# A change to a kernel

A Trainium2 kernel in raw Bass. Each change is traced through the code before it is run; then its result is given, and at the end why.

## The inputs

From the reference program:

~~~python
D_MODEL = 2048
BATCH = 1
SEQ = 256
DEPTH = 2
CHUNK = 64
D_MIX = D_MODEL
N_MIXERS = 4
GROUP_W = D_MIX // N_MIXERS
LRU_HEADS = 4
LRU_BLOCK = GROUP_W // LRU_HEADS
LRU_CONV = 4
LRU_C = 8.0
SCONV_W = 3
GLA_HEADS = 4
GLA_DK = GROUP_W // (2 * GLA_HEADS)
GLA_DV = GROUP_W // GLA_HEADS
GLA_RANK = 16
GLA_TAU = 16.0
ATT_HEADS = 4
ATT_HD = GROUP_W // ATT_HEADS
ATT_PREV_CHUNKS = 8
ATT_BAND = ATT_PREV_CHUNKS + 1
REL_CLIP = 256
N_GROUPS = 4
EXPERTS_PER_GROUP = 4
N_EXPERTS = N_GROUPS * EXPERTS_PER_GROUP
TOP_K = 2
D_EXPERT = D_MODEL // 4
LN_EPS = 1e-5
RMS_EPS = 1e-6
DN_ALPHA = (2 * DEPTH) ** 0.25
DN_BETA = (8 * DEPTH) ** -0.25
IN_SPLITS = (GROUP_W, GROUP_W,
             GROUP_W, GROUP_W, GROUP_W,
             GLA_HEADS * GLA_DK, GLA_HEADS * GLA_DK, GROUP_W, GROUP_W, GLA_RANK,
             GROUP_W, GROUP_W, GROUP_W)
D_IN = sum(IN_SPLITS)
SPLIT_POINTS = tuple(int(p) for p in np.cumsum(IN_SPLITS)[:-1])
~~~

The reference program's inputs, by name, type and shape:

~~~text
x: float32 [1, 256, 2048]
ln0_g: float32 [2048]
ln0_b: float32 [2048]
w_in: float32 [2, 2048, 5648]
conv_a_w: float32 [2, 4, 512]
conv_a_b: float32 [2, 512]
lru_wa: float32 [2, 4, 128, 128]
lru_ba: float32 [2, 512]
lru_wx: float32 [2, 4, 128, 128]
lru_bx: float32 [2, 512]
lru_lam: float32 [2, 512]
conv_b_w: float32 [2, 3, 512]
gla_wa2: float32 [2, 16, 256]
gla_ba2: float32 [2, 256]
gla_norm_w: float32 [2, 512]
att_rel_bias: float32 [2, 4, 513]
w_out: float32 [2, 2048, 2048]
ln1_g: float32 [2, 2048]
ln1_b: float32 [2, 2048]
w_rg: float32 [2, 2048, 4]
b_rg: float32 [2, 4]
w_re: float32 [2, 2048, 16]
b_re: float32 [2, 16]
w_gate: float32 [2, 16, 2048, 512]
w_up: float32 [2, 16, 2048, 512]
w_down: float32 [2, 16, 512, 2048]
ln2_g: float32 [2, 2048]
ln2_b: float32 [2, 2048]
~~~

## The kernel

This version passes the check below. Parts that the changes do not touch are left out, as marked.

~~~python
from contextlib import ExitStack
import itertools
import numpy as np
import concourse.bass as bass
from concourse import mybir
F32 = mybir.dt.float32
F32R = mybir.dt.float32r
I32 = mybir.dt.int32
U32 = mybir.dt.uint32
ALU = mybir.AluOpType
ACT = mybir.ActivationFunctionType
AX = mybir.AxisListType
P = 128
BLK = 32
KB = 256
BIG = 3.0e38
NEG = -1.0e30
W_IN = [("cqk", 2560), ("ax", 0), ("cv", 3072), ("dq", 4112), ("dk", 4624), ("cg", 3584), ("dv", 5136),
        ("ag", 512), ("bc", 1536), ("bh", 2048), ("bb", 1024)]
TOKEN_MAJOR = ("cv", "dv")
C_A = 4096
RANK = 16
MIX_K = (8, 0, 12, 4)
ROWS = {"conv_a_w": (0, 16), "conv_a_b": (16, 4), "lru_ba": (20, 4), "lru_bx": (24, 4), "lru_lam": (28, 4),
        "conv_b_w": (32, 12), "gla_ba2": (44, 2), "gla_norm_w": (46, 4)}
NROWS = 50
class Signal:
    def __init__(self, sem, per_layer):
        self.sem, self.per_layer = sem, per_layer
    def at(self, layer, k):
        return layer * self.per_layer + k
def trunk(nc, x, ln0_g, ln0_b, w_in, conv_a_w, conv_a_b, lru_wa, lru_ba, lru_wx, lru_bx, lru_lam, conv_b_w,
          gla_wa2, gla_ba2, gla_norm_w, att_rel_bias, w_out, ln1_g, ln1_b, w_rg, b_rg, w_re, b_re,
          w_gate, w_up, w_down, ln2_g, ln2_b, out):
    _, T, D = x.shape
    L, E = w_gate.shape[0], w_gate.shape[1]
    F = w_gate.shape[3]
    KD = D // P
    KF = F // P
    NT = T // P
    CH = 64
    HEADS = 4
    G = w_rg.shape[2]
    NR = G + E
    NB_MAX = 2 * T // BLK + E
    N_IN = len(W_IN)
    N_OUT = D // 512
    NQ = 4 * (N_IN + N_OUT)
    UNITS = 6
    AHEAD = 3
    SLOTS = 9
    PER_E = 6
    FIXED = 2
    assert NQ % UNITS == 0 and T == 256 and D == 2048 and F == 512
    ALPHA = float((2 * L) ** 0.25)
    LN_EPS, RMS_EPS = 1e-5, 1e-6
    LRU_C, TAU = 8.0, 16.0
    ctx = ExitStack()
    with ctx:
        def sb(name, shape, dt=F32):
            return ctx.enter_context(nc.sbuf_tensor(name, shape, dt))
        def semaphore(name):
            return ctx.enter_context(nc.semaphore(name))
        def signal(name, per_layer):
            return Signal(semaphore(name), per_layer)
        h = sb("h", [P, NT, D])
        room_at = (nc.sbuf_base + 31) // 32 * 32
        room = sb("room", [P, 184 * KB])
        ring_at, arena_at = room_at, room_at + 96 * 1024
        SLOT_KIB = (64, 80, 112, 0, 16, 128, 32, 48, 96)
        def part(name, shape, at):
            return nc.alloc_sbuf_tensor_at(name, shape, F32R, offset=at)
        def area(kib, words):
            return room[:, (96 + kib) * KB:(96 + kib) * KB + words]
        def unit(kib):
            return area(kib, 1024)
        def late(kib, words):
            return room[:, (64 + kib) * KB:(64 + kib) * KB + words]
        def blocks(ap, n):
            return ap.rearrange("p (b t) -> p b t", b=n)
        hT_hi = part("hT_hi", [P, KD, T], arena_at)
        hT_lo = part("hT_lo", [P, KD, T], arena_at + 16 * 1024)
        w_hi = [part(f"w_hi_{i}", [P, 4, 512], at) for i, at in enumerate(
            (arena_at + 32 * 1024, arena_at + 40 * 1024, ring_at + 48 * 1024, ring_at + 56 * 1024))]
        w_lo = [part(f"w_lo_{i}", [P, 4, 512], ring_at + 8 * 1024 * i) for i in range(UNITS)]
# ... lines 86 to 89 left out
        c_qk, a_qT, b_c = unit(48), unit(48), unit(48)
        c_aT, c_wa2 = area(52, T), area(53, 256)
        c_wca = area(54, KD * 32).rearrange("p (k r) -> p k r", k=KD)
        c_sq, b_p = unit(52), unit(52)
        a_PT = blocks(area(52, HEADS * 384), HEADS)
        c_bcum, c_t1 = area(56, 512), area(58, 512)
        c_rs, b_cv = unit(56), unit(56)
        c_qd, c_ki, c_ke = area(60, 512), area(62, 512), area(64, 512)
        r_g, a_H = unit(60), area(62, 1024)
        r_x, a_kT, b_h = unit(66), unit(66), unit(66)
        r_w = area(70, 1024).rearrange("p (m h j) -> p m h j", m=2, h=HEADS)
        r_d = unit(70)
        c_keT = area(74, 512).rearrange("p (t c) -> p t c", t=NT)
        c_scT = blocks(unit(76), 8)
        a_P = blocks(area(74, HEADS * 384), HEADS)
        c_v, c_g = unit(80), unit(80)
        c_state = area(84, 3 * 256).rearrange("p (n b v) -> p n b v", n=3, b=2)
        a_v = unit(84)
        mix_at = {8: (80, 84), 0: (70, 74), 12: (0, 4), 4: (8, 12)}
        mix_hi = {k: part(f"mix_hi_{k}", [P, 4, T], arena_at + a * 1024) for k, (a, _) in mix_at.items()}
        mix_lo = {k: part(f"mix_lo_{k}", [P, 4, T], arena_at + b * 1024) for k, (_, b) in mix_at.items()}
        gb = area(48, 2 * D).rearrange("p (m n) -> p m n", m=2)
        wr = area(64, KD * 32).rearrange("p (k n) -> p k n", k=KD)
        hT_r = area(66, KD * T).rearrange("p (k t) -> p k t", k=KD)
        wb = area(66, KD * 32).rearrange("p (k n) -> p k n", k=KD)
        wb_sum = area(68, 32)
        lgp = area(82, T)
        h_k = area(66, NT * D).rearrange("p (t k q) -> p t k q", t=NT, k=KD)
        xrow, xe, yraw = area(64, 512), area(85, 512), area(48, 512)
        place, place_2 = area(50, T), area(51, T)
        place_l, place_l2 = area(56, T), area(57, T)
        rows = area(52, 4 * T).rearrange("p (r t) -> p r t", r=4)
        wide = area(74, D)
        hmid, sgate, hmT = area(82, P), area(82, 2 * P)[:, P:2 * P], area(87, 2 * P)[:, P:2 * P]
        hot = area(87, NT * BLK).rearrange("p (t s) -> p t s", t=NT)
        block_iota = area(87, 3 * BLK)[:, 2 * BLK:3 * BLK]
        slot_col = area(87, 3 * BLK + 1)[:, 3 * BLK:3 * BLK + 1]
        par_rows = area(60, P)
        ident, ones, before, anti = sb("ident", [P, P]), sb("ones", [P, P]), sb("before", [P, P]), sb("anti", [P, P])
        causal = sb("causal", [P, P])
# ... lines 130 to 136 left out
        limits = sb("limits", [P, T // BLK - 1])
        slot_of = sb("slot_of", [P, 1])
        stats = sb("stats", [P, NT, 4, 6])
        mv = sb("mv", [P, NT, 2])
# ... lines 141 to 145 left out
        def small(at, shape):
            n = int(np.prod(shape))
            ap = area(83, 512)[:, at:at + n]
            if len(shape) == 2:
                return ap.rearrange("p (a b) -> p a b", b=shape[1])
            return ap.rearrange("p (a b c) -> p a b c", b=shape[1], c=shape[2])
        def early(at, shape):
            ap = xe[:, at:at + int(np.prod(shape))]
            if len(shape) == 3:
                return ap.rearrange("p (a b c) -> p a b c", b=shape[1], c=shape[2])
            return ap.rearrange("p (a b c d) -> p a b c d", b=shape[1], c=shape[2], d=shape[3])
        above, equal = early(0, (NT, 5, 4, 4)), early(160, (NT, 5, 4, 4))
        lg, rank = early(320, (NT, 5, 4)), early(360, (NT, 5, 4))
        sel, gap = early(400, (NT, 1, 4)), early(408, (NT, 4, 4))
        ex, top_1 = small(256, (NT, 5)), small(272, (NT, 5, 1))
        gval, wts = small(266, (NT, 1)), small(268, (2, NT, 1))
        M = small(294, (3, NT, 16))
        pos, pos12 = small(390, (NT, 16)), small(422, (2, NT, 1))
        tab = small(426, (3, 16))
        total = small(474, (1, 1))
        key, expert_at, tabf = small(475, (1, 16))[:, 0, :], small(491, (1, 16))[:, 0, :], small(294, (3, 16))
        sorted_by, sorted_blocks = small(0, (16, 16)), lgp.rearrange("p (e n) -> p e n", e=16)
        table_by = yraw.rearrange("p (r e n) -> p r e n", r=2, e=16)
        t32 = sb("t32", [P, 2, NT, 16])
        hot_2 = sb("hot_2", [P, 2, NT, BLK])
        over = sb("over", [P, 16, T // BLK - 1])
        carry = sb("carry", [P, 1])
        tabi = sb("tabi", [P, 6, 16], I32)
        first_key = sb("first_key", [P, 16])
        ps = ctx.enter_context(nc.psum_tensor("ps", [P, 8, 512], F32))
        def banks(b, n):
            return ps[:, b:b + n, :].rearrange("p b n -> p (b n)")
        def w_raw(i):
            return room[:, i * 2048:i * 2048 + 2048].rearrange("p (k n) -> p k n", k=4)
        def slot_words(u):
            at = SLOT_KIB[u % SLOTS] * KB
            return room[:, at:at + 4096]
        def unit_gu(u):
            return slot_words(u).rearrange("p (m k n) -> p m k n", m=2, k=4)
        def unit_down(u):
            return slot_words(u).rearrange("p (f n) -> p f n", f=2)
        w_loaded = [semaphore(f"w_loaded_{i}") for i in range(UNITS)]
        w_rounded, w_split, w_used = (signal(n, NQ) for n in ("w_rounded", "w_split", "w_used"))
        unit_loaded = [semaphore(f"unit_loaded_{s}") for s in range(SLOTS)]
        x_loaded = [[semaphore(f"x_loaded_{t}{i}") for i in range(2)] for t in range(NT)]
        par_loaded, lnc_loaded, lnc0_loaded = semaphore("par_loaded"), semaphore("lnc_loaded"), semaphore("lnc0_loaded")
        mask_ready = signal("mask_ready", 1)
        small_loaded, bias_loaded = signal("small_loaded", 16 * 5), signal("bias_loaded", 16)
        pads_ready = semaphore("pads_ready")
        router_loaded = signal("router_loaded", 16 * 4)
        lru_loaded = signal("lru_loaded", 16 * 2)
        gb_in_loaded = semaphore("gb_in_loaded")
        gb1_loaded = signal("gb1_loaded", 32)
        stored = semaphore("stored")
        consts = semaphore("consts")
        par_T, par_ready = semaphore("par_T"), semaphore("par_ready")
        sp_in, sp_exp, cs_ready = semaphore("sp_in"), semaphore("sp_exp"), semaphore("cs_ready")
        eps_ready = semaphore("eps_ready")
        place_last, sc_last, last_added, std_last = (
            signal("place_last", 1), signal("sc_last", 4 * NT), signal("last_added", 4 * NT), signal("std_last", NT))
        var_ready, std_ready = semaphore("var_ready"), semaphore("std_ready")
        xn_ready = [semaphore(f"xn_ready_{t}") for t in range(NT)]
        xnT_done, hT_act, hT_dve = (semaphore(n) for n in ("xnT_done", "hT_act", "hT_dve"))
        h_ready = semaphore("h_ready")
        hT_rounded, hT_split = signal("hT_rounded", 5), signal("hT_split", 5)
        z_evac = signal("z_evac", 2 * (N_IN - 1))
        out_first, res_add = signal("out_first", 1), signal("res_add", 2 * N_OUT)
        att_scores, att_max, att_exp, att_prob = (signal(n, 1) for n in ("att_scores", "att_max", "att_exp", "att_prob"))
        att_pT, att_pTs, att_o, att_done = (signal(n, 1) for n in ("att_pT", "att_pTs", "att_o", "att_done"))
        ca_done, ca_evac, la_done, la_abs, la_ln, bc_ready = (
            signal(n, 1) for n in ("ca_done", "ca_evac", "la_done", "la_abs", "la_ln", "bc_ready"))
        exps_ready, qk_ready, sc_zero = (signal(n, 1) for n in ("exps_ready", "qk_ready", "sc_zero"))
        ke_T, ke_evac, gsc_done, gsc_evac = (signal(n, 1) for n in ("ke_T", "ke_evac", "gsc_done", "gsc_evac"))
        kv_done, state_ready, go_done, sq_ready, ms_done, ms_sqrt, rs_done, gla_done = (
            signal(n, 1) for n in ("kv_done", "state_ready", "go_done", "sq_ready", "ms_done", "ms_sqrt", "rs_done",
                                   "gla_done"))
        u_ready, gates_done, gates_free, at_ready, om_ready, mult_ready, lru_done = (
            signal(n, 1) for n in ("u_ready", "gates_done", "gates_free", "at_ready", "om_ready", "mult_ready",
                                   "lru_done"))
        mixb_ready = signal("mixb_ready", 2)
        mix_rounded, mix_split = signal("mix_rounded", 4), signal("mix_split", 4)
        lgp_done, lgp_ready = signal("lgp_done", NT), signal("lgp_ready", NT)
        half_turned, hr_act, hr_dve = signal("half_turned", 4 * NT), signal("hr_act", 6), signal("hr_dve", 2)
        wr_ready, wb_done = signal("wr_ready", 1), signal("wb_done", 1)
        fold_ready = semaphore("fold_ready")
        logits_done, ex_in, ex_ready, m_ready, ranks_done, tab_ready = (
            signal(n, 1) for n in ("logits_done", "ex_in", "ex_ready", "m_ready", "ranks_done", "tab_ready"))
        gain_done, hk_ready = signal("gain_done", 1), signal("hk_ready", NT)
        spread_done, spread_ready, wts_ready = (signal(n, 1) for n in ("spread_done", "spread_ready", "wts_ready"))
        tab_first = signal("tab_first", 1)
        first_hot, first_gathered, first_rows, first_turned = (
            signal(n, 1) for n in ("first_hot", "first_gathered", "first_rows", "first_turned"))
        hot_ready, xrow_done, xrow_ready, xT_done, xe_ready, gu_done, sg_ready, hm_ready, hmT_done, hmT_ready = (
            semaphore(n) for n in ("hot_ready", "xrow_done", "xrow_ready", "xT_done", "xe_ready", "gu_done",
                                   "sg_ready", "hm_ready", "hmT_done", "hmT_ready"))
        y_done, y_ready, place_ready, sc_done, added = (
            semaphore(n) for n in ("y_done", "y_ready", "place_ready", "sc_done", "added"))
        gu_quarter, y_half = [semaphore(f"gu_quarter_{i}") for i in range(3)], semaphore("y_half")
        block = ctx.enter_context(nc.Block())
        def expert_row(eng, row, e):
            lo, hi = {0: (1, T // BLK), 1: (0, 4096), 2: (0, E - 1), 3: (1, 4096), 4: (E, NB_MAX), 5: (E - 1, 4096)}[row]
            return eng.value_load(tabi[0:1, row, bass.ds(e, 1)], min_val=lo, max_val=hi)
        def bank_order(head):
            return (head % 2) * 2 + head // 2
        def load_parameters(eng, l):
            for name, ap in (("conv_a_w", conv_a_w), ("conv_b_w", conv_b_w)):
                r0, n = ROWS[name]
                eng.dma_start(par_rows[l * NROWS + r0:l * NROWS + r0 + n, :],
                              ap[l].rearrange("k (b c) -> (k b) c", c=P)).then_inc(par_loaded, 16)
            for name, ap in (("conv_a_b", conv_a_b), ("lru_ba", lru_ba), ("lru_bx", lru_bx), ("lru_lam", lru_lam),
                             ("gla_ba2", gla_ba2), ("gla_norm_w", gla_norm_w)):
                r0, n = ROWS[name]
                eng.dma_start(par_rows[l * NROWS + r0:l * NROWS + r0 + n, :],
                              ap[l].rearrange("(b c) -> b c", c=P)).then_inc(par_loaded, 16)
        @block.sync
        def _(eng):
            def load_quarter(l, n):
                s, q = n // 4, n % 4
                if s < N_IN:
                    c0 = W_IN[s][1]
                    src = w_in[l, :, c0:c0 + 512].rearrange("(p k) n -> p k n", k=KD)[:, 4 * q:4 * q + 4, :]
                else:
                    c0, k0 = (s - N_IN) * 512, MIX_K[q]
                    src = w_out[l, :, c0:c0 + 512].rearrange("(k p) n -> p k n", p=P)[:, k0:k0 + 4, :]
                if n >= UNITS:
                    eng.wait_ge(w_used.sem, w_used.at(l, n - UNITS + 1))
                eng.dma_start(w_raw(n % UNITS), src).then_inc(w_loaded[n % UNITS], 16)
# ... lines 273 to 295 left out
            def load_vectors(g, b):
                for m, v in enumerate((g, b)):
                    eng.dma_start(gb_in[:, m, :], v.rearrange("(o n) -> o n", o=1).to_broadcast([P, D])
                                  ).then_inc(gb_in_loaded, 16)
            for t in range(NT):
# ... lines 301 to 304 left out
            for l in range(L):
                for m, w in enumerate((lru_wa, lru_wx)):
                    eng.dma_start(r_w[:, m, :, :], w[l].rearrange("h i j -> i h j")).then_inc(lru_loaded.sem, 16)
                for n in range(UNITS, 18):
# ... lines 309 to 312 left out
                              ap=[[1, P], [att_rel_bias.shape[2], HEADS], [1, T]])
                eng.dma_start(blocks(a_H, HEADS), src).then_inc(bias_loaded.sem, 16)
                for n in range(18, 40):
                    load_quarter(l, n)
                eng.wait_ge(att_pT.sem, att_pT.at(l, 1))
                eng.dma_start(wr[:, :, 0:G], w_rg[l].rearrange("(p k) g -> p k g", k=KD)).then_inc(router_loaded.sem, 16)
                eng.dma_start(wr[:, :, G:NR], w_re[l].rearrange("(p k) g -> p k g", k=KD)).then_inc(router_loaded.sem, 16)
                eng.dma_start(br[:, 0:G], b_rg[l:l + 1].to_broadcast([P, G])).then_inc(router_loaded.sem, 16)
                eng.dma_start(br[:, G:NR], b_re[l:l + 1].to_broadcast([P, E])).then_inc(router_loaded.sem, 16)
                for n in range(40, NQ):
                    load_quarter(l, n)
                eng.wait_ge(mix_split.sem, mix_split.at(l, 4))
                for m, v in enumerate((ln1_g, ln1_b)):
                    eng.dma_start(gb[:, m, :], v[l:l + 1].to_broadcast([P, D])).then_inc(gb1_loaded.sem, 16)
                def weights(w, e):
                    if e < FIXED:
                        return w[l, e]
                    return w.rearrange("l e a b -> (l e) a b")[bass.ds(l * E + number, 1)].rearrange("o a b -> (o a) b")
                for u in range(PER_E * E):
                    e, i = u // PER_E, u % PER_E
                    if e == FIXED and i == 0:
                        eng.wait_ge(tab_ready.sem, tab_ready.at(l, 1))
                    if e >= FIXED and i == 0:
                        number = expert_row(eng, 2, e)
                    if u >= SLOTS:
                        if u == SLOTS:
                            eng.wait_ge(tab_first.sem, tab_first.at(l, 1))
                        if u == SLOTS or (u - SLOTS) % PER_E == 0:
                            last_block = expert_row(eng, 3, (u - SLOTS) // PER_E)
                        eng.wait_ge((*gu_quarter, gu_done, y_half, y_done)[(u - SLOTS) % PER_E], last_block)
                    elif u == 2:
# ... lines 344 to 350 left out
                    if i < 4:
                        for m, w in enumerate((w_gate, w_up)):
                            src = weights(w, e).rearrange("(p k) n -> p k n", k=KD)
                            eng.dma_start(unit_gu(u)[:, m], src[:, 4 * i:4 * i + 4, :]).then_inc(unit_loaded[u % SLOTS], 16)
# ... lines 355 to 361 left out
                else:
                    eng.wait_ge(y_done, expert_row(eng, 3, E - 1))
                    load_vectors(ln2_g[l], ln2_b[l])
            eng.wait_ge(h_ready, NT * L + 1)
# ... lines 366 to 371 left out
        def var_count(n, t):
            return NT * ((n + 1) // 2) + t + 1
# ... lines 374 to 403 left out
            def affine(vectors):
                for t in range(NT):
                    eng.tensor_tensor(h[:, t, :], h[:, t, :], vectors[:, 0, :], ALU.mult)
                eng.drain()
                for t in range(NT):
                    eng.tensor_tensor(h[:, t, :], h[:, t, :], vectors[:, 1, :], ALU.add).then_inc(h_ready, 1)
# ... lines 410 to 422 left out
        def _(eng):
            def round_w(l, n):
                if n >= 4:
                    eng.wait_ge(w_used.sem, w_used.at(l, n - 3))
                eng.wait_ge(w_loaded[n % UNITS], 16 * (l * (NQ // UNITS) + n // UNITS + 1))
                eng.activation(w_hi[n % 4][:], w_raw(n % UNITS), ACT.Copy).then_inc(w_rounded.sem, 1)
            def root(n, t):
                eng.wait_ge(var_ready, var_count(n, t))
                eng.activation(rstd[:, t, 0:1], rstd[:, t, 1:2], ACT.Sqrt).then_inc(std_ready, 1)
            def transposed(n, c, dst):
                eng.wait_ge(xnT_done, n // 2 * 8 + c + 1)
                for k in (2 * c, 2 * c + 1):
                    last = eng.activation(dst[:, k, :], ps[:, c, (k % 2) * T:(k % 2) * T + T], ACT.Identity,
                                          bias=lnc[:, n, 1, k:k + 1], scale=lnc[:, n, 0, k:k + 1])
                last.then_inc(hT_act, 1)
            def entry(l):
                def rounded(q, k0=0):
                    if k0 != 0 or q > 0:
                        eng.wait_ge(hT_dve, 4 * l + q + 1)
                    k = slice(4 * q + k0, 4 * q + (4 if q else k0 + 2))
                    eng.activation(hT_hi[:, k, :], hT[:, k, :], ACT.Copy).then_inc(hT_rounded.sem, 1)
# ... lines 444 to 471 left out
            for l in range(L):
                def rounds(first, end):
                    for n in range(first, end):
                        round_w(l, n)
                def evacuate(s, dst, func=ACT.Copy, scale=1.0):
                    b = 2 * (s % 2)
                    eng.wait_ge(w_used.sem, w_used.at(l, 4 * s + 4))
                    for i in range(2):
                        eng.activation(dst[:, i * 512:i * 512 + 512], ps[:, b + i, :], func, scale=scale
                                       ).then_inc(z_evac.sem, 1)
# ... lines 482 to 565 left out
                def round_mix(k):
                    eng.activation(mix_hi[k][:], mixT[:, k:k + 4, :], ACT.Copy).then_inc(mix_rounded.sem, 1)
# ... lines 568 to 580 left out
                def half_evac(t, b):
                    eng.wait_ge(half_turned.sem, half_turned.at(l, 4 * t + b + 1))
                    eng.activation(hT_r[:, 4 * b:4 * b + 4, t * P:t * P + P], ps[:, 4 - 4 * t + b, :], ACT.Copy
                                   ).then_inc(hr_act.sem, 1)
                def logits_evac(t):
                    eng.wait_ge(lgp_done.sem, lgp_done.at(l, t + 1))
                    eng.activation(lgp[:, t * P:t * P + P], ps[:, 4, t * P:t * P + P], ACT.Copy).then_inc(lgp_ready.sem, 1)
# ... lines 588 to 592 left out
                for b in range(0, 4, 2):
                    half_evac(1, b)
                logits_evac(1)
                for t in range(NT):
                    eng.activation(h_k[:, t], h[:, t, :].rearrange("a (p k) -> a k p", k=KD), ACT.Copy
                                   ).then_inc(hk_ready.sem, 1)
                eng.wait_ge(ex_in.sem, ex_in.at(l, 1))
                eng.activation(ex, ex, ACT.Exp).then_inc(ex_ready.sem, 1)
                def copy_of(done, count, dst, b, ready):
                    eng.wait_ge(done, count)
                    eng.activation(dst, ps[:, b, 0:dst.shape[1]], ACT.Copy).then_inc(ready, 1)
                copy_of(first_gathered.sem, first_gathered.at(l, 1), xrow, 3, first_rows.sem)
                eng.wait_ge(gain_done.sem, gain_done.at(l, 1))
                eng.wait_ge(spread_done.sem, spread_done.at(l, 1))
                eng.activation(rows.rearrange("p r t -> p (r t)"), banks(4, 2), ACT.Copy).then_inc(spread_ready.sem, 1)
                eng.wait_ge(tab_first.sem, tab_first.at(l, 1))
                g0, nb = expert_row(eng, 1, 0), expert_row(eng, 4, 0)
                with eng.Fori(0, nb) as j:
                    g = g0 + j
                    eng.wait_ge(gu_done, g + 1)
                    eng.activation(sgate, ps[:, 0, 0:P], ACT.Silu).then_inc(sg_ready, 1)
                    copy_of(xrow_done, g + 1, xrow, 3, xrow_ready)
                    copy_of(hmT_done, g + 1, hmT, 1, hmT_ready)
                    copy_of(y_done, g + 1, yraw, 2, y_ready)
                eng.activation(sums[:, 0, 4:5], eps_col[:], ACT.Sqrt)
                if l + 1 < L:
# ... lines 619 to 632 left out
        def _(eng):
            def turn(n, early):
                def part(c, t):
                    for k in (2 * c, 2 * c + 1):
                        o = (k % 2) * T + t * P
                        last = eng.transpose(ps[:, c, o:o + P], h[:, t, k:D:KD], ident[:])
                    return last
# ... lines 640 to 647 left out
            def keep_busy(n, bank):
                for _ in range(n):
                    eng.matmul(ps[:, bank, 0:P], ones[:], ident[:], start=True, stop=True)
            def after_turn(n):
                eng.wait_ge(hT_act, 2 * n + 1)
                keep_busy(6, 0)
# ... lines 654 to 657 left out
            for l in range(L):
# ... lines 659 to 790 left out
                def turn_half(t):
                    eng.wait_ge(xn_ready[t], 2 * l + 2)
                    for b in range(4):
                        for k in range(4):
                            last = eng.transpose(ps[:, 4 - 4 * t + b, k * P:k * P + P], h[:, t, 4 * b + k:D:KD], ident[:])
                        last.then_inc(half_turned.sem, 1)
                def router(t):
                    eng.wait_ge(hr_act.sem, hr_act.at(l, 4 + 2 * t))
                    if t:
                        eng.wait_ge(hr_dve.sem, hr_dve.at(l, 2))
                    for k in range(KD):
                        c = 32 * (k % 4)
                        last = eng.matmul(ps[c:c + 32, 4, t * P:t * P + P], wr[:, k, :], hT_r[:, k, t * P:t * P + P],
                                          start=(k < 4), stop=(k >= KD - 4), tile_position=(0, c))
                    last.then_inc(lgp_done.sem, 1)
                    eng.wait_ge(lgp_ready.sem, lgp_ready.at(l, t + 1))
                    return eng.matmul(ps[:, 5, t * NR:t * NR + NR], lgp[:, t * P:t * P + P], fold[:, 0:NR],
                                      start=True, stop=True)
# ... lines 809 to 815 left out
                    def half(q, t):
                        n, k0 = 4 * s + q, MIX_K[q]
                        if t == 0:
                            eng.wait_ge(w_split.sem, w_split.at(l, n + 1))
                        for k in range(4):
                            hi, lo = w_hi[n % 4][:, k, :], w_lo[n % UNITS][:, k, :]
                            for j, (m, w) in enumerate(((mix_hi[k0], hi), (mix_hi[k0], lo), (mix_lo[k0], hi))):
                                last = eng.matmul(ps[:, b + t, :], m[:, k, t * P:t * P + P], w,
                                                  start=(q == 0 and k == 0 and j == 0), stop=(q == 3 and k == 3 and j == 2))
                        return last
# ... lines 826 to 855 left out
                def gather(ready, count, done):
                    eng.wait_ge(ready, count)
                    for t in range(NT):
                        for c in range(4):
                            r0 = BLK * c
                            last = eng.matmul(ps[r0:r0 + BLK, 3, :], hot[:, t, :],
                                              h_k[:, t, 4 * c:4 * c + 4, :],
                                              start=(t == 0), stop=(t == NT - 1), tile_position=(0, r0))
                    last.then_inc(done, 1)
                def turn_rows(ready, count, done):
                    eng.wait_ge(ready, count)
                    for q in range(4):
                        last = eng.transpose(ps[:, 3, q * P:q * P + P], xrow[:, q * P:q * P + P], ident[:])
                    last.then_inc(done, 1)
                def scatter(g, t):
                    if t == 0:
                        eng.wait_ge(place_ready, g + 1)
                        eng.wait_ge(y_ready, g + 1)
                    for c in range(4):
                        r0 = BLK * c
                        eng.wait_ge(added, g * 8 + 4 * t + c + 13)
                        eng.matmul(ps[:, 4 + c, :], place[r0:r0 + BLK, t * P:t * P + P], yraw[r0:r0 + BLK, :],
                                   start=True, stop=True, tile_position=(r0, 0)).then_inc(sc_done, 1)
                def expert_block(g, first_unit, period):
                    def loaded(u):
                        per_layer = len(range(u % SLOTS, PER_E * E, SLOTS))
                        eng.wait_ge(unit_loaded[u % SLOTS], period * 64 + 32 * (per_layer * l + u // SLOTS + 1))
# ... lines 883 to 914 left out
                    last.then_inc(y_done, 1)
                eng.wait_ge(hk_ready.sem, hk_ready.at(l, NT))
                gather(first_hot.sem, first_hot.at(l, 1), first_gathered.sem)
                eng.wait_ge(tab_first.sem, tab_first.at(l, 1))
                g0, nb = expert_row(eng, 1, 0), expert_row(eng, 4, 0)
                turn_rows(first_rows.sem, first_rows.at(l, 1), first_turned.sem)
# ... lines 921 to 927 left out
                def expert(e, first_unit, period):
                    if first_unit == PER_E * FIXED:
                        eng.wait_ge(tab_ready.sem, tab_ready.at(l, 1))
                    n, g1 = expert_row(eng, 0, e), expert_row(eng, 1, e)
                    with eng.Fori(0, n) as j:
                        expert_block(g1 + j, first_unit, period)
# ... lines 934 to 937 left out
                eng.wait_ge(place_last.sem, place_last.at(l, 1))
                eng.wait_ge(y_ready, g0 + nb + 1)
                for t in range(NT):
                    for c in range(4):
                        r0 = BLK * c
                        if t == 0:
                            eng.wait_ge(added, (g0 + nb) * 8 + c + 13)
                        eng.matmul(ps[:, 4 - 4 * t + c, :], place_l[r0:r0 + BLK, t * P:t * P + P], yraw[r0:r0 + BLK, :],
                                   start=True, stop=True, tile_position=(r0, 0)).then_inc(sc_last.sem, 1)
# ... lines 947 to 952 left out
        def _(eng):
            def tt(o, a, b, op):
                return eng.tensor_tensor(o, a, b, op)
            def ts(o, a, s1, s2, op0, op1=None):
                return eng.tensor_scalar(o, a, s1, s2, op0, op1) if op1 is not None else eng.tensor_scalar(o, a, s1, None, op0)
            def split_w(l, n):
                eng.wait_ge(w_rounded.sem, w_rounded.at(l, n + 1))
                tt(w_lo[n % UNITS][:], w_raw(n % UNITS), w_hi[n % 4][:].bitcast(F32), ALU.subtract
                   ).then_inc(w_split.sem, 1)
            def variance(t, eps):
                eng.drain()
                eng.bn_aggr(mv[:, t, :], stats[:, t, :, :].rearrange("p c s -> p (c s)"))
                eng.drain()
                ts(rstd[:, t, 1:2], mv[:, t, 1:2], eps, None, ALU.add).then_inc(var_ready, 1)
            def normalize(n, t):
                eng.wait_ge(std_ready, var_count(n, t))
                eng.reciprocal(rstd[:, t, 1:2], rstd[:, t, 0:1])
                eng.drain()
                ts(h[:, t, :], h[:, t, :], mv[:, t, 0:1], rstd[:, t, 1:2], ALU.subtract, ALU.mult).then_inc(xn_ready[t], 1)
            def transposed(n, c, dst):
                eng.wait_ge(xnT_done, n // 2 * 8 + c + 1)
                for k in (2 * c, 2 * c + 1):
                    last = ts(dst[:, k, :], ps[:, c, (k % 2) * T:(k % 2) * T + T], lnc[:, n, 0, k:k + 1],
                              lnc[:, n, 1, k:k + 1], ALU.mult, ALU.add)
                last.then_inc(hT_dve, 1)
            def entry(l):
                def rest(q, k0=0):
                    eng.wait_ge(hT_rounded.sem, hT_rounded.at(l, q + 2 if q else k0 // 2 + 1))
                    k = slice(4 * q + k0, 4 * q + (4 if q else k0 + 2))
                    tt(hT_lo[:, k, :], hT[:, k, :], hT_hi[:, k, :].bitcast(F32), ALU.subtract).then_inc(hT_split.sem, 1)
# ... lines 983 to 1012 left out
            def softplus():
# ... lines 1014 to 1034 left out
                ts(cs[:], s3, LRU_C, None, ALU.mult)
                ts(csn[:], s3, -LRU_C, None, ALU.mult).then_inc(cs_ready, 1)
            eng.wait_ge(consts, 1)
            eng.tensor_reduce(fold[:], ident[:].rearrange("p (c n) -> p n c", c=4), AX.X, ALU.add).then_inc(fold_ready, 1)
# ... lines 1039 to 1042 left out
            for l in range(L):
                def splits(first, end):
                    for n in range(first, end):
                        split_w(l, n)
                def column(name, i):
                    return par[:, l, ROWS[name][0] + i:ROWS[name][0] + i + 1]
# ... lines 1049 to 1088 left out
                def tap(d):
                    for b in range(4):
                        last = eng.scalar_tensor_tensor(u[:, b, d:T], xin[:, b, 0:T - d],
                                                        column("conv_a_w", (3 - d) * 4 + b), u[:, b, d:T],
                                                        ALU.mult, ALU.add)
                    return last
# ... lines 1095 to 1173 left out
                def rest_mix(n, k):
                    eng.wait_ge(mix_rounded.sem, mix_rounded.at(l, n))
                    tt(mix_lo[k][:], mixT[:, k:k + 4, :], mix_hi[k][:].bitcast(F32), ALU.subtract
                       ).then_inc(mix_split.sem, 1)
# ... lines 1178 to 1187 left out
                for b in range(4):
                    ts(cv[:, b, :], pp[:, b, :], column("conv_b_w", 8 + b), None, ALU.mult)
                for d in range(1, 3):
                    splits(43 + d, 44 + d)
                    eng.drain()
                    for b in range(4):
                        eng.scalar_tensor_tensor(cv[:, b, d:T], pp[:, b, 0:T - d], column("conv_b_w", (2 - d) * 4 + b),
                                                 cv[:, b, d:T], ALU.mult, ALU.add)
                eng.drain()
                splits(46, 47)
                eng.wait_ge(w_used.sem, w_used.at(l, 4 * N_IN))
                for i in range(2):
                    tt(mixT[:, 4 + 2 * i:6 + 2 * i, :].rearrange("p k t -> p (k t)"), b_cv[:, i * 512:i * 512 + 512],
                       ps[:, i, :], ALU.mult).then_inc(mixb_ready.sem, 1)
                rest_mix(3, 12)
                rest_mix(4, 4)
                splits(47, 49)
                def residual(c, t):
                    sl = h[:, t, c * 512:c * 512 + 512]
                    eng.scalar_tensor_tensor(sl, sl, ALPHA, ps[:, 2 * ((N_IN + c) % 2) + t, :], ALU.mult, ALU.add
                                             ).then_inc(res_add.sem, 1)
                    eng.drain()
                    eng.bn_stats(stats[:, t, c, :], sl)
                for c in range(N_OUT - 1):
                    splits(49 + 4 * c, min(51 + 4 * c, NQ))
                    eng.wait_ge(w_used.sem, w_used.at(l, 4 * (N_IN + c) + 4))
                    residual(c, 0)
                    splits(51 + 4 * c, min(52 + 4 * c, NQ))
                    residual(c, 1)
                    splits(52 + 4 * c, min(53 + 4 * c, NQ))
                    if c == 0:
                        eng.wait_ge(router_loaded.sem, router_loaded.at(l, 64))
                        if l == 0:
                            eng.wait_ge(lnc_loaded, 16 * 4 * L)
                        gain, shift_ = (lnc[:, 2 * l + 1, i, :].rearrange("p (k o) -> p k o", o=1).to_broadcast([P, KD, 32])
                                        for i in range(2))
                        tt(wb, wr, shift_, ALU.mult)
# ... lines 1225 to 1299 left out
                def mark(ready):
                    tt(hot_2[:], block_iota.rearrange("p (o u s) -> p o u s", o=1, u=1).to_broadcast([P, 2, NT, BLK]),
                       pos12.to_broadcast([P, 2, NT, BLK]), ALU.is_equal)
                    eng.drain()
                    tt(hot, hot_2[:, 0], hot_2[:, 1], ALU.add).then_inc(ready, 1)
                    ts(block_iota, block_iota, float(BLK), None, ALU.add)
                    eng.drain()
# ... lines 1307 to 1313 left out
                eng.scalar_tensor_tensor(tabi[:, 5, 0:1], total[:, 0, :], 1.0, carry[:], ALU.subtract, ALU.add
                                         ).then_inc(tab_first.sem, 1)
                eng.wait_ge(ex_ready.sem, ex_ready.at(l, 1))
                eng.tensor_reduce(gval, ex[:, :, 0:4], AX.X, ALU.add)
# ... lines 1318 to 1324 left out
                def take_rows(done, count):
                    g_, b_ = (lnc[:, 2 * l + 1, i, :].rearrange("p (c q o) -> p q c o", q=4, o=1).to_broadcast([P, 4, 4, BLK])
                              for i in range(2))
                    x4 = xe.rearrange("p (q c s) -> p q c s", q=4, c=4)
                    eng.wait_ge(done, count)
                    tt(x4, ps[:, 3, :].rearrange("p (q c s) -> p q c s", q=4, c=4), g_, ALU.mult)
                    eng.drain()
                    tt(x4, x4, b_, ALU.add).then_inc(xe_ready, 1)
                def add_block(g, t):
                    for c in range(4):
                        eng.wait_ge(sc_done, g * 8 + 4 * t + c + 1)
                        sl = h[:, t, c * 512:c * 512 + 512]
                        tt(sl, sl, ps[:, 4 + c, :], ALU.add).then_inc(added, 1)
                def hidden(g):
                    eng.wait_ge(sg_ready, g + 1)
                    tt(hmid, sgate, ps[:, 0, P:2 * P], ALU.mult).then_inc(hm_ready, 1)
                def place_rows():
                    eng.scalar_tensor_tensor(place, rows[:, 0, :], slot_col, rows[:, 2, :], ALU.is_equal, ALU.mult)
                    eng.scalar_tensor_tensor(place_2, rows[:, 1, :], slot_col, rows[:, 3, :], ALU.is_equal, ALU.mult)
                    eng.drain()
                    tt(place, place, place_2, ALU.add).then_inc(place_ready, 1)
                    ts(slot_col, slot_col, float(BLK), None, ALU.add)
                take_rows(first_turned.sem, first_turned.at(l, 1))
                eng.wait_ge(first_gathered.sem, first_gathered.at(l, 1))
                mark(hot_ready)
                eng.wait_ge(gb1_loaded.sem, gb1_loaded.at(l, 32))
                eng.wait_ge(hk_ready.sem, hk_ready.at(l, NT))
                tt(h[:, 0, :], h[:, 0, :], gb[:, 0, :], ALU.mult)
                tt(h[:, 1, :], h[:, 1, :], gb[:, 0, :], ALU.mult).then_inc(gain_done.sem, 1)
                eng.tensor_copy(slot_col, slot_of[:])
                tt(carry[:], carry[:], total[:, 0, :], ALU.add)
                eng.tensor_reduce(expert_at, sorted_by, AX.X, ALU.add)
                eng.tensor_copy(tab[:, 2, :], iota[:, 0:16])
                eng.drain()
                tt(sorted_by, expert_at.rearrange("p (o n) -> p o n", o=1).to_broadcast([P, 16, 16]),
                   iota[:, 0:16].rearrange("p (e o) -> p e o", o=1).to_broadcast([P, 16, 16]), ALU.is_equal)
                eng.drain()
                for r0, r1 in ((0, 2), (2, 3)):
                    n = r1 - r0
                    tt(table_by[:, 0:n], tab[:, r0:r1].rearrange("p r (o e) -> p r o e", o=1).to_broadcast([P, n, 16, 16]),
                       sorted_by.rearrange("p (o n) e -> p o n e", o=1).to_broadcast([P, n, 16, 16]), ALU.mult)
                    eng.drain()
                    eng.tensor_reduce(tabf[:, r0:r1], table_by[:, 0:n], AX.X, ALU.add)
                    eng.drain()
                eng.tensor_copy(tabi[:, 0:3, FIXED:], tabf[:, :, FIXED:])
                tt(tabi[:, 3, FIXED:], tabf[:, 0, FIXED:], tabf[:, 1, FIXED:], ALU.add).then_inc(tab_ready.sem, 1)
                eng.wait_ge(spread_ready.sem, spread_ready.at(l, 1))
                eng.memset(place, 0.0).then_inc(place_ready, 1)
                eng.wait_ge(tab_first.sem, tab_first.at(l, 1))
                g0, nb = expert_row(eng, 1, 0), expert_row(eng, 4, 0)
                hidden(g0)
                tt(h[:, 0, :], h[:, 0, :], gb[:, 1, :], ALU.add)
                tt(h[:, 1, :], h[:, 1, :], gb[:, 1, :], ALU.add)
                eng.drain()
                with eng.Fori(0, nb - 1) as j:
                    g = g0 + j
                    add_block(g, 0)
                    take_rows(xT_done, g + 1)
                    add_block(g, 1)
                    place_rows()
                    mark(hot_ready)
                    hidden(g + 1)
                last = expert_row(eng, 5, 0)
                add_block(last, 0)
                eng.scalar_tensor_tensor(place_l, rows[:, 0, :], slot_col, rows[:, 2, :], ALU.is_equal, ALU.mult)
                eng.scalar_tensor_tensor(place_l2, rows[:, 1, :], slot_col, rows[:, 3, :], ALU.is_equal, ALU.mult)
                eng.drain()
                tt(place_l, place_l, place_l2, ALU.add).then_inc(place_last.sem, 1)
# ... lines 1393 to 1424 left out
_INS = ['x', 'ln0_g', 'ln0_b', 'w_in', 'conv_a_w', 'conv_a_b', 'lru_wa', 'lru_ba', 'lru_wx', 'lru_bx', 'lru_lam',
        'conv_b_w', 'gla_wa2', 'gla_ba2', 'gla_norm_w', 'att_rel_bias', 'w_out', 'ln1_g', 'ln1_b', 'w_rg', 'b_rg',
        'w_re', 'b_re', 'w_gate', 'w_up', 'w_down', 'ln2_g', 'ln2_b']
def kernel(**inputs):
# ... lines 1429 to 1434 left out
    for name in _INS:
        a = _np.ascontiguousarray(inputs[name])
        arrays[f"in_{name}_dram"] = a
        args.append(nc.dram_tensor(f"in_{name}_dram", a.shape, _mybir.dt.from_np(a.dtype), kind="ExternalInput").ap())
    args.append(nc.dram_tensor("out_0_dram", inputs["x"].shape, _mybir.dt.float32, kind="ExternalOutput").ap())
# ... lines 1440 to 1443 left out
~~~

## The check

Each version is built for the chip and then run in the instruction-level simulator with its race detector on. The run must end, and the outputs must be finite and agree with the reference within bounds. A version can fail by a data race, a semaphore race, a deadlock, NaN or inf, wrong values, a read of memory that it has not written, or a refusal by the build. The simulator fills memory that was never written with NaN and refuses most reads of bytes that still belong to an earlier tile. The race detector takes semaphore waits and drains, with what follows from them, as order. Queue order serves between TensorE's matmuls and transposes, except in the row-tile case below; on another engine it does not order a compute instruction's write after an earlier compute instruction's read, whatever the distance. It also counts as data races, when nothing orders them, two engines on one PSUM bank and 32-partition quadrant, reads included; two matmuls from different row tiles of one tiling mode into one bank and quadrant; and two Pool instructions in which different Q7 cores both read or both write the same 16 partitions, the cores being counted from each operand's start partition. A wait on an engine's compute instruction covers its earlier compute instructions. Most reads of SBUF or PSUM bytes last written under another tensor's name are refused, padding included.

## Change 1, to the kernel above

~~~diff
--- before.py
+++ after.py
@@ -108,7 +108,7 @@
         mix_at = {8: (80, 84), 0: (70, 74), 12: (0, 4), 4: (8, 12)}
         mix_hi = {k: part(f"mix_hi_{k}", [P, 4, T], arena_at + a * 1024) for k, (a, _) in mix_at.items()}
         mix_lo = {k: part(f"mix_lo_{k}", [P, 4, T], arena_at + b * 1024) for k, (_, b) in mix_at.items()}
-        gb = area(48, 2 * D).rearrange("p (m n) -> p m n", m=2)
+        gain_1 = area(56, D)
         wr = area(64, KD * 32).rearrange("p (k n) -> p k n", k=KD)
         hT_r = area(66, KD * T).rearrange("p (k t) -> p k t", k=KD)
         wb = area(66, KD * 32).rearrange("p (k n) -> p k n", k=KD)
@@ -165,7 +165,7 @@
         total = small(474, (1, 1))
         key, expert_at, tabf = small(475, (1, 16))[:, 0, :], small(491, (1, 16))[:, 0, :], small(294, (3, 16))
         sorted_by, sorted_blocks = small(0, (16, 16)), lgp.rearrange("p (e n) -> p e n", e=16)
-        table_by = yraw.rearrange("p (r e n) -> p r e n", r=2, e=16)
+        table_by = area(60, 512).rearrange("p (r e n) -> p r e n", r=2, e=16)
         t32 = sb("t32", [P, 2, NT, 16])
         hot_2 = sb("hot_2", [P, 2, NT, BLK])
         over = sb("over", [P, 16, T // BLK - 1])
@@ -230,7 +230,7 @@
         fold_ready = semaphore("fold_ready")
         logits_done, ex_in, ex_ready, m_ready, ranks_done, tab_ready = (
             signal(n, 1) for n in ("logits_done", "ex_in", "ex_ready", "m_ready", "ranks_done", "tab_ready"))
-        gain_done, hk_ready = signal("gain_done", 1), signal("hk_ready", NT)
+        yraw_zero, hk_ready = signal("yraw_zero", 1), signal("hk_ready", NT)
         spread_done, spread_ready, wts_ready = (signal(n, 1) for n in ("spread_done", "spread_ready", "wts_ready"))
         tab_first = signal("tab_first", 1)
         first_hot, first_gathered, first_rows, first_turned = (
@@ -322,8 +322,9 @@
                 for n in range(40, NQ):
                     load_quarter(l, n)
                 eng.wait_ge(mix_split.sem, mix_split.at(l, 4))
-                for m, v in enumerate((ln1_g, ln1_b)):
-                    eng.dma_start(gb[:, m, :], v[l:l + 1].to_broadcast([P, D])).then_inc(gb1_loaded.sem, 16)
+                eng.dma_start(gain_1, ln1_g[l:l + 1].to_broadcast([P, D])).then_inc(gb1_loaded.sem, 16)
+                eng.wait_ge(yraw_zero.sem, yraw_zero.at(l, 1))
+                eng.dma_start(yraw[0:P:BLK, :], ln1_b[l].rearrange("(c n) -> c n", c=4)).then_inc(gb1_loaded.sem, 16)
                 def weights(w, e):
                     if e < FIXED:
                         return w[l, e]
@@ -602,7 +603,6 @@
                     eng.wait_ge(done, count)
                     eng.activation(dst, ps[:, b, 0:dst.shape[1]], ACT.Copy).then_inc(ready, 1)
                 copy_of(first_gathered.sem, first_gathered.at(l, 1), xrow, 3, first_rows.sem)
-                eng.wait_ge(gain_done.sem, gain_done.at(l, 1))
                 eng.wait_ge(spread_done.sem, spread_done.at(l, 1))
                 eng.activation(rows.rearrange("p r t -> p (r t)"), banks(4, 2), ACT.Copy).then_inc(spread_ready.sem, 1)
                 eng.wait_ge(tab_first.sem, tab_first.at(l, 1))
@@ -1201,6 +1201,7 @@
                        ps[:, i, :], ALU.mult).then_inc(mixb_ready.sem, 1)
                 rest_mix(3, 12)
                 rest_mix(4, 4)
+                eng.memset(yraw, 0.0).then_inc(yraw_zero.sem, 1)
                 splits(47, 49)
                 def residual(c, t):
                     sl = h[:, t, c * 512:c * 512 + 512]
@@ -1349,16 +1350,20 @@
                 mark(hot_ready)
                 eng.wait_ge(gb1_loaded.sem, gb1_loaded.at(l, 32))
                 eng.wait_ge(hk_ready.sem, hk_ready.at(l, NT))
-                tt(h[:, 0, :], h[:, 0, :], gb[:, 0, :], ALU.mult)
-                tt(h[:, 1, :], h[:, 1, :], gb[:, 0, :], ALU.mult).then_inc(gain_done.sem, 1)
+                for t in range(NT):
+                    tt(h[:, t, :], h[:, t, :], gain_1, ALU.mult)
+                eng.wait_ge(spread_ready.sem, spread_ready.at(l, 1))
+                ts(place, slot_of[:].to_broadcast([P, T]), 0.0, None, ALU.is_equal).then_inc(place_ready, 1)
                 eng.tensor_copy(slot_col, slot_of[:])
+                eng.wait_ge(tab_first.sem, tab_first.at(l, 1))
+                g0, nb = expert_row(eng, 1, 0), expert_row(eng, 4, 0)
                 tt(carry[:], carry[:], total[:, 0, :], ALU.add)
                 eng.tensor_reduce(expert_at, sorted_by, AX.X, ALU.add)
                 eng.tensor_copy(tab[:, 2, :], iota[:, 0:16])
                 eng.drain()
                 tt(sorted_by, expert_at.rearrange("p (o n) -> p o n", o=1).to_broadcast([P, 16, 16]),
                    iota[:, 0:16].rearrange("p (e o) -> p e o", o=1).to_broadcast([P, 16, 16]), ALU.is_equal)
-                eng.drain()
+                hidden(g0)
                 for r0, r1 in ((0, 2), (2, 3)):
                     n = r1 - r0
                     tt(table_by[:, 0:n], tab[:, r0:r1].rearrange("p r (o e) -> p r o e", o=1).to_broadcast([P, n, 16, 16]),
@@ -1368,14 +1373,6 @@
                     eng.drain()
                 eng.tensor_copy(tabi[:, 0:3, FIXED:], tabf[:, :, FIXED:])
                 tt(tabi[:, 3, FIXED:], tabf[:, 0, FIXED:], tabf[:, 1, FIXED:], ALU.add).then_inc(tab_ready.sem, 1)
-                eng.wait_ge(spread_ready.sem, spread_ready.at(l, 1))
-                eng.memset(place, 0.0).then_inc(place_ready, 1)
-                eng.wait_ge(tab_first.sem, tab_first.at(l, 1))
-                g0, nb = expert_row(eng, 1, 0), expert_row(eng, 4, 0)
-                hidden(g0)
-                tt(h[:, 0, :], h[:, 0, :], gb[:, 1, :], ALU.add)
-                tt(h[:, 1, :], h[:, 1, :], gb[:, 1, :], ALU.add)
-                eng.drain()
                 with eng.Fori(0, nb - 1) as j:
                     g = g0 + j
                     add_block(g, 0)
~~~

### Trace

1. The diff, in order.
 - `gb` (area 48..64 KiB) becomes `gain_1 = area(56, D)`, 2048 words, area 56..64.
 - `table_by` moves from `yraw` (area 48..50) to `area(60, 512)`, area 60..62.
 - The signal `gain_done` is replaced by `yraw_zero`, one per layer.
 - SP: `ln1_g` goes to `gain_1`; after `yraw_zero`, `ln1_b` goes to `yraw[0:P:BLK, :]`; each adds 16 to `gb1_loaded`.
 - ACT: the `gain_done` wait before `rows` is written goes.
 - DVE: `memset(yraw, 0.0)` after `rest_mix(4, 4)`.
 - DVE: the gain multiply stays without its increment; `place` is now a one-hot of `slot_of == 0`; the waits on `spread_ready` and `tab_first`, and `hidden(g0)`, move up; one drain goes; the `gb[:, 1]` adds go.

2. The idea: the dummy first scatter (g0, formerly with `place` zero) now adds the shift. With `yraw` rows 0, 32, 64, 96 holding the four 512-word pieces of `ln1_b`, `scatter` uses `place[r0:r0+32, ...]` against `yraw[r0:r0+32, :]` into bank 4+c. `place` must be one on partitions 0, 32, 64, 96. `slot_of` is a [P,1] constant compared with `rows`, paired with `slot_col += BLK`, and `hot` is 32 wide, so slot_of is p mod 32. Its fill is left out, but all four row groups must reach tokens in `place_rows`, so value 0 sits on exactly those partitions. Piece c of `ln1_b` is columns 512c..512c+511, which `add_block` adds to `h[:, t, c*512:...]`. Column order agrees.

3. Does the scatter's first trip read `yraw` after the ln1_b load and before ACT rewrites it? `scatter(g, 0)` waits `place_ready >= g+1` and `y_ready >= g+1`. For g = g0 = 0, `y_ready` reaches 1 only through some increment; the Fori's `copy_of(y_done, g+1, yraw, 2, y_ready)` gives the (g+1)th. So `y_ready = g0 + 1` would follow the first expert block's copy into `yraw`, unless one extra increment exists. The tail waits `y_ready >= g0 + nb + 1` for place_last. With nb copies per layer, the total after layer 0 is nb, yet the tail wants nb + 1 there. So one initial increment exists in an omitted line, and `scatter(g0)` sees the value before the first copy. In layer 1, g0 = nb, the tail of layer 0 being met at nb + 1, so the count stands at g0 + 1 already. The dummy scatter therefore reads `yraw` before this layer's first copy. In the old code yraw then held table products, finite, times zero.

4. Is the first copy into `yraw` ordered after the dummy scatter's reads? That copy waits `y_done >= g+1`, which PE issues at the end of `expert_block`, `last.then_inc(y_done, 1)`, with the scatter inside the block before that. The scatter call's line is left out; the old arrangement had the same read/write pair, and matmuls complete in order, so the wait covers it if the call precedes `y_done`. The loop's `add_block(g, 0)` for j=0 before `take_rows(xT_done, g+1)` agrees.

5. Does the dummy's result reach `h` once per token? `added` has offset 13 with 8 per block: the DVE loop runs nb-1 trips of two `add_block`s (8), then `last` and the left-out tail, so block g0's scatter is added at trip 0. Block nb-1's scatter carries the y of block nb-2, and `place_last` carries the last y. All nb dummy/real pieces are consumed. With nb >= 16 trip 0 exists. Value per token: 1 x ln1_b plus 31 zeros, exact apart from fp32 matmul precision.

6. Is the memset of `yraw` clear of other users of area 48..50? `c_qk`, `a_qT`, `b_c` occupy 48..52. `b_c` feeds the conv-b product before `cv`; the last reader is the `pp` product on an earlier step (left out). `b_cv` is area 56..60 and `b_p` 52..56, so the mixb step reads `b_cv`, not `b_c`. `cv` taps read `pp`, which is b_p. So `b_c`'s reader finished before `cv` work, with drains (`eng.drain()` in the tap loop) between on the same engine. Earlier readers, PE on `a_qT`, precede the ACT write of `b_c`. Old gb load on 48.. waited only `mix_split` 4, so the region was free by then; the memset sits right after `rest_mix(4, 4)` on the queue. The b_c read by DVE is followed by a drain, closing write-after-read.

7. `gain_1` on 56..64 after `mix_split` 4: `b_cv` 56..60 was read by DVE before `mix_split` 4, the increment covering earlier instructions. `r_g` (60..64) is covered as the old gb covered it. `par_rows` is at 60, early only. In the prior code gb row 1 held 56..64, so the overlap set is a subset.

8. Who else uses 56..64 while `gain_1` lives? `place_l`, `place_l2` at 56..58 are written after the loop, far after the multiply with drains between. `table_by` 60..62 lies in `gain_1`'s second quarter-half and is written by DVE after the multiply read it. Same engine write after read needs a wait or a drain: after the `tt(h[:, t, :], ..., gain_1)` come `eng.drain()` (after the `tensor_copy(tab...)`), then `sorted_by`, `hidden(g0)`, then `table_by`. Closed by that drain.

9. `rows` at 52..56 was under the gb gain row; ACT's `gain_done` wait protected it. `gain_1` no longer touches 52..56, so the ACT write only conflicts with old tenants (`b_p`, DVE reads before `mix_split`) and last layer's reads; ACT's wait on `spread_done`, through PE on DVE's routing, comes later. `place` at 50..51 and `place_2` at 51: DVE writes `place` after old `b_c` reads, drained.

10. The removed drain between `sorted_by` write and its read in `table_by`. `sorted_by` is `small(0, (16,16))`, words 0..255 of area 83. `hidden(g0)` stands between: wait on `sg_ready`, then one `tt(hmid, ...)`. `hidden` contains no drain. Does the wait supply the order? `sg_ready >= g0+1` comes from ACT after `gu_done`, from PE; PE's block depends on `xe_ready` and earlier DVE work, all before `sorted_by` was written. Does PE need `place_ready` g0+1 first? That too precedes `sorted_by`. So no chain covers the `sorted_by` write.

11. Could anything else order that read after write? The check takes semaphore waits and drains as order; queue order on DVE is said not to order a write after an earlier read, and the statement says queue order serves between TensorE instructions. The Trainium skill's Vector page says a DRAIN between ops does not make a same-engine read-after-write safe, yet that one intervening DVE op removes the staleness seen on the chip. Here the op between is `tt(hmid, ...)`, [128, 128] elements. The check's wording singles out write after read "whatever the distance", which leaves read after write at a distance of one instruction possibly ordered.

12. Does the passing code rely on that distance? `mark`: `tt(hot)` then `ts(block_iota)`, then drain. `ts(h)` in `normalize` is preceded by reciprocal and drain. `residual`: drain before bn_stats. In `place_rows`, `place_2` then drain. Before the loop, `expert_at` is written, then `tensor_copy(tab)`, then drain. In `take_rows` the two ops have a drain. In `affine`, two instructions `t=0, t=1` then a drain, although the t=0 pair has one op between. The kernel's printed code drains even at distance two, and the removed drain was replaced by an op that stands exactly one between, which looks like reliance on the intervening op.

13. `hmid` is area(82): words 0..127, and `sgate` 128..255; `lgp` and `sorted_blocks` share 82. `sorted_blocks` reads happened before `tab_first`, drained. `hidden` moved up: its wait needs `gu_done` g0+1 from PE, needing `xe_ready` from `take_rows` and weights, all already issued; `tab_ready` is needed only for experts >= 2 and SP units >= 12. Block 0 uses units 0..5. If expert 0 has no blocks, `expert` has n >= 1 (row 0 bound lo 1). No cycle.

14. SP: `yraw_zero` precedes the `splits(47, 49)` on DVE; weight loads up to NQ were already issued before the SP wait, and `mix_split` 4 comes just before. No cycle. `gb1_loaded` at 32 per layer is intact. Partition-strided source of four rows is a legal DMA. In `ts(place, slot_of[:].to_broadcast(...), 0.0, ...)` the operands are legal. `place` rewriting later in `place_rows` follows `sc_done`.

15. `place_ready` now precedes later work; PE reads `yraw` in the scatter after DVE waited `gb1_loaded` 32, so the DMA is covered transitively. Layer 1's memset of `yraw` follows layer 0's last scatter through `sc_last`, read by DVE.

16. Weighing: the data flow of the shift is right, and space, counts and waits close. The riskiest access is `table_by`'s read of `sorted_by`, with `hidden(g0)` in place of a drain. The wait in `hidden` does not cover the write; only the intervening instruction does. The stated rule names write after read as unordered at any distance, implying distance matters for read after write, and the skill reports that one op between clears it. The forecast leans to a pass, with a data race on `sorted_by` as the main alternative.

Verdict before the run: it passes the check (chance of passing: 66 in 100).

### Result

The version failed with a data race.

~~~text
RaceCondition: Single-core race (core 0)
READ(room) without proper synchronization with prior op WRITE(room) which is DVE instruction #300, but this READ is only synchronized with DVE instructions through #299.
Prior Instruction I-10608 : DVE TensorTensor out=[dt.float32@room_set+45824:[[47104, 128], [1, 256]]] in=[dt.float32@room_set+46315:[[47104, 128], [0, 16], [1, 16]], dt.float32@iota_set:[[32, 128], [1, 16], [0, 16]]] op=AluOpType.is_equal 
Current Instruction I-10613 : DVE TensorTensor out=[dt.float32@room_set+39936:[[47104, 128], [1, 512]]] in=[dt.float32@room_set+46250:[[47104, 128], [16, 2], [0, 16], [1, 16]], dt.float32@room_set+45824:[[47104, 128], [0, 2], [1, 256]]] op=AluOpType.mult 
~~~

## Trying a fix

Step 10 found it: offset 45824 = (96 + 83) * 256 is `sorted_by`, written by DVE instruction #300 (I-10608); I-10613 reads it while writing 39936, `table_by`, ordered only through #299. `hidden(g0)` replaced the drain; the order must return.

~~~diff
--- before.py
+++ after.py
@@ -1364,4 +1364,5 @@
                 tt(sorted_by, expert_at.rearrange("p (o n) -> p o n", o=1).to_broadcast([P, 16, 16]),
                    iota[:, 0:16].rearrange("p (e o) -> p e o", o=1).to_broadcast([P, 16, 16]), ALU.is_equal)
+                eng.drain()
                 hidden(g0)
                 for r0, r1 in ((0, 2), (2, 3)):
~~~

The drain completes the `sorted_by` write before `hidden(g0)` and the first `table_by` product, so the reported read is ordered. It adds no count, wait or space, and cannot close a cycle, since it waits only for earlier DVE work. The remaining risk is a second fault in the shift path: the strided load into `yraw`, its left-out earlier users, or the values of `slot_of` in left-out lines. The accesses traced there look ordered. Chance of passing: 85 in 100.

The patched version passed the check.

The run confirms that the added `eng.drain()` closes the race, and that the shift through `yraw` gives right values in the simulator; the patched version was not run on a chip. It cures the fault. It gives up the removal of this one drain: `hidden(g0)` again follows the drain instead of taking its place. A drain directly after `hidden(g0)`, before the `table_by` loop, would serve as well.

## Why change 1 failed

The deciding rule is the check's: for DVE instructions only semaphore waits and drains, with what follows from them, count as order, and an op in between does not. Before the change the `eng.drain()` directly after the write protected the read.

For the chip, the Trainium skill's Vector page reports that one intervening DVE op removed the staleness it measured, and the `hmid` op is one. That suggests, without proving it, that only the checker objects here.

The trace in hindsight. Step 10 rightly showed that no chain covers the write. Step 11 then went wrong: the checker's phrase about a write after a read, "whatever the distance", was taken as "possibly ordered" for read after write, and a chip measurement about one intervening op was carried over to the checker. The check's own text accepts semaphore waits and drains as order, and limits queue order to TensorE, so an unordered read after write was already a data race.

Step 12 had the evidence: the printed code drains at distance two, as between `eng.tensor_reduce(expert_at, ...)` and its reader with a `tensor_copy` in between. It read the missing drain as reliance instead of a fault. Step 16 repeated step 11's reading and demoted a pair that step 10 had shown to be unordered.

Smaller slips: step 8 calls 60..62 the "second quarter-half" of `gain_1`; it is the third quarter of 56..64, and the step's finding stands. Step 1 counts one removed drain, but the diff removes two: the one after the `sorted_by` write and the one after the `gb[:, 1]` adds; only the first matters to this race. Step 5 speaks of "all nb" pieces; the dummy and nb blocks make nb + 1, the last carried by `place_last`. Step 14 calls the partition-strided side of the `ln1_b` load its source; `yraw[0:P:BLK, :]` is the destination.

To carry over. When a change removes a DVE drain and puts another instruction with a wait there, check that the wait's chain starts at the write the drain covered or at a later DVE compute instruction. If it does not, and no other drain or wait orders the pair, this checker calls the later read a race, whatever instruction stands in between.
